# A change to a kernel

A Trainium2 kernel in raw Bass. Each change is traced through the code before it is run; then its result is given, and at the end why.

## The inputs

From the reference program:

~~~python
D_MODEL = 1024
BATCH = 1
SEQ = 256
DEPTH = 2
DEC_BATCH = 8
DEC_SEQ = 1
PAST_LEN = 2048
PAGE_SIZE = 128
D_MIX = D_MODEL
D_CONV = D_MIX // 2
D_LRU = D_MIX - D_CONV
N_LRU_HEADS = 8
LRU_HEAD_DIM = D_LRU // N_LRU_HEADS
SHORT_CONV_W = 3
LRU_CONV_W = 4
LRU_C = 8.0
D_IN = 3 * D_CONV + 2 * D_LRU
N_MEM = 256
N_MEM_HEADS = 4
MEM_HEAD_DIM = D_MODEL // N_MEM_HEADS
D_FF = 2816
N_EXPERTS = 8
TOP_K = 2
D_FF_EXPERT = 1408
N_DENSE = (DEPTH + 1) // 2
N_MOE = DEPTH // 2
EPS = 1e-6
kernel_name = 'hybrid_shortconv_rglru_xattn_moe_step'
~~~

The reference program's inputs, by name, type and shape:

~~~text
x_prompt: float32 [1, 256, 1024]
x_sample: float32 [8, 1, 1024]
state_shortconv: float32 [2, 8, 2, 512]
state_lru_conv: float32 [2, 8, 3, 512]
state_lru_h: float32 [2, 8, 512]
cache_mem_k: float32 [2, 8, 256, 4, 256]
cache_mem_v: float32 [2, 8, 256, 4, 256]
mem_prompt: float32 [1, 256, 1024]
norm_mix: float32 [2, 1024]
w_in: float32 [2, 1024, 2560]
w_short_conv: float32 [2, 3, 512]
w_lru_conv: float32 [2, 4, 512]
b_lru_conv: float32 [2, 512]
w_lru_a: float32 [2, 8, 64, 64]
b_lru_a: float32 [2, 512]
w_lru_x: float32 [2, 8, 64, 64]
b_lru_x: float32 [2, 512]
lru_lambda: float32 [2, 512]
norm_conv_out: float32 [2, 512]
norm_lru_out: float32 [2, 512]
w_mix_out: float32 [2, 1024, 1024]
norm_xattn: float32 [2, 1024]
norm_mem: float32 [2, 1024]
w_q: float32 [2, 1024, 1024]
w_k: float32 [2, 1024, 1024]
w_v: float32 [2, 1024, 1024]
w_o: float32 [2, 1024, 1024]
norm_ffn: float32 [2, 1024]
w_ff_gate: float32 [1, 1024, 2816]
w_ff_up: float32 [1, 1024, 2816]
w_ff_down: float32 [1, 2816, 1024]
w_router: float32 [1, 1024, 8]
w_moe_gate: float32 [1, 8, 1024, 1408]
w_moe_up: float32 [1, 8, 1024, 1408]
w_moe_down: float32 [1, 8, 1408, 1024]
norm_final: float32 [1024]
~~~

## The kernel

This version passes the check below. Parts that the changes do not touch are left out, as marked.

~~~python
import concourse.bass as bass
from concourse import mybir
from contextlib import ExitStack
import numpy as np
D = 1024
KT = D // 128
SEQ, DEC = 256, 8
T = SEQ + DEC
DEPTH = 2
G = 4
NZ = 20
MEM = 256
# ... lines 13 to 15 left out
E, FE = 8, 1408
FET = FE // 128
EPS = 1e-6
AREA = 20800
# ... lines 20 to 22 left out
GQ, DQ = 352, 256
TT = ((0, 128), (128, 128), (256, 8))
PAIR_CHUNKS = 24
# ... lines 26 to 31 stand in the diff
LAYER0 = (0, LAYER_CHUNKS + FFN_CHUNKS)
GU0, DOWN0 = LAYER_CHUNKS, LAYER_CHUNKS + 22
MOE0 = LAYER0[1] + LAYER_CHUNKS
# ... lines 35 to 46 left out
PK = {}
_at = 0
for _k, _n in _w.items():
    PK[_k] = _at
# ... lines 51 to 54 left out
def build(nc, x_in, mem_in, pk_in, dense_in, gu_in, down_in, moe_in, lru_in, router_in, cache_in,
# ... lines 56 to 58 left out
    ALU, ACT, AX = mybir.AluOpType, mybir.ActivationFunctionType, mybir.AxisListType
    ctx = ExitStack()
    with ctx:
        def sb(name, shape, dt=f32):
            return ctx.enter_context(nc.sbuf_tensor(name, shape, dt))
        def sem(name):
            return ctx.enter_context(nc.semaphore(name))
# ... lines 66 to 69 left out
        a_hi = sb("a_hi", [128, KT, T], f32r)
        a_lo = sb("a_lo", [128, KT, T], f32r)
        pk = sb("pk", [128, DEPTH, NPK])
        ones = sb("ones", [128, 128])
        ident = sb("ident", [128, 128])
        epsb = sb("epsb", [128, 1])
        warm = sb("warm", [128, 1])
        sml = sb("sml", [128, G, NOC])
        nsp = sb("nsp", [128, DEPTH, 2, G])
        spt = sb("spt", [128, 4, DEPTH, G])
        rt = sb("rt", [128, T])
        rstd = sb("rstd", [128, T])
# ... lines 82 to 84 left out
        base = probe - AREA * 4
        def at(name, offset, shape, dt=f32):
            size = int(np.prod(shape[1:])) * (2 if dt == bf16 else 4)
            assert offset + size <= AREA * 4, name
            return nc.alloc_sbuf_tensor_at(name, shape, dt, offset=base + offset)
# ... lines 90 to 99 left out
        sq = at("sq", 40960, [128, KT, T])
# ... lines 101 to 103 left out
        hf = at("hf", 71040, [128, KT, T])
# ... lines 105 to 111 left out
        o_s = at("o_s", 75008, [128, D])
        h_hi = at("h_hi", 24576, [128, FFT, T], f32r)
# ... lines 114 to 121 stand in the diff
        xg_lo = at("xg_lo", 32768, [128, KT, 256], f32r)
        oh = at("oh", 40960, [128, 3, 256], f32r)
        oht = at("oht", 44032, [128, 2, T], f32r)
        sgm = at("sgm", 46144, [128, 2, GQ])
# ... lines 126 to 132 stand in the diff
        top = at("top", 34688, [128, 3, 8])
        topi = at("topi", 34784, [128, 3, 8], u32)
        topf = at("topf", 34880, [128, 3, 8])
        m1 = at("m1", 80576, [128, 3, E])
        m2 = at("m2", 80672, [128, 3, E])
        msk = at("msk", 35168, [128, 3, E], bf16)
        gt = at("gt", 80768, [128, 3, 4])
        tri = at("tri", 35296, [128, 128], bf16)
# ... lines 141 to 146 stand in the diff
        cnt_i = at("cnt_i", 80512, [128, 8], i32)
        gs = at("gs", 80544, [128, 2])
        ps = ctx.enter_context(nc.psum_tensor("ps", [128, 8, 512], f32))
        raw_full = [sem(f"raw_full{i}") for i in range(RAWS)]
        spare_full = [sem(f"spare_full{i}") for i in range(2)]
        hi_done, lo_done, pe_done, evac = sem("hi_done"), sem("lo_done"), sem("pe_done"), sem("evac")
# ... lines 153 to 155 left out
        consts, dve_c = sem("consts"), sem("dve_chain")
        n_sq, n_ss, n_rt, n_h, n_hi, n_lo = (sem(n) for n in (
            "norm_squares", "norm_sum", "norm_root", "norm_scaled", "norm_hi", "norm_lo"))
# ... lines 159 to 167 left out
        comb_ready, sp_ready = sem("combine_weights"), sem("softplus_ready")
        n_fold, pool_c, iu_done, sc_done = (sem(n) for n in (
            "norm_squares_folded", "pool_chain", "lru_gated_input", "short_conv_done"))
        cache_used, zeros, cx_done = sem("cache_used"), sem("masks_zeroed"), sem("short_conv_input")
        silu_done, ff_h = sem("silu_done"), sem("ff_h_ready")
        tk_mm, tk_cp, wr_ready, lg_mm, lg_cp, lt_mm, rk_in, rk_mm, route = (sem(n) for n in (
            "tok_major_mm", "tok_major_copied", "router_split", "logits_mm", "logits_copied", "logits_t_mm",
# ... lines 175 to 182 stand in the diff
        class Chain:
            def __init__(self, eng, s):
                self.eng, self.sem, self.n, self.off = eng, s, 0, 0
            def __call__(self, ins):
                ins.then_inc(self.sem, 1)
# ... lines 188 to 194 stand in the diff
            return buf[:, 4 * e + q, 0:DQ]
# ... lines 196 to 209 stand in the diff
        @block.sync
        def _(sp):
# ... lines 212 to 269 left out
            for j in range(2):
                sp.wait_ge(n_h, nh_of("fin", 4 * j + 4))
                sp.dma_start(y_out[:, 4 * j:4 * j + 4], hf[:, 4 * j:4 * j + 4]).then_inc(s_y, 16)
            sp.wait_ge(s_y, 32)
# ... lines 274 to 290 stand in the diff
                fold_chain.wait()
                pool.tensor_tensor(buf[:, 0], buf[:, 0], buf[:, 1], ALU.add).then_inc(n_fold, 1)
            pool.memset(ones[:], 1.0).then_inc(consts, 1)
            pool.memset(ident[:], 0.0).then_inc(consts, 1)
# ... lines 295 to 298 left out
            for l in range(DEPTH):
# ... lines 300 to 327 left out
                if l == DEPTH - 1:
# ... lines 329 to 332 left out
                    pool.memset(wr_hi[:].bitcast(f32), 0.0).then_inc(consts, 1)
                    pool.memset(wr_lo[:].bitcast(f32), 0.0).then_inc(consts, 1)
# ... lines 335 to 349 stand in the diff
            def hi(off, k, s):
# ... lines 351 to 357 left out
            def step(off, k, body=None, first=False):
                if not first:
                    hi(off, k + 2, 0)
                if body:
                    body()
                if first:
                    hi(off, k + 2, 0)
                hi(off, k + 2, 1)
            def load_table(function):
                act.activation(warm[:], epsb[:], function)
            def square(dst, src):
                act.activation(dst, src, ACT.Square).then_inc(n_sq, 1)
            def root(name, scale):
                w = MEM if name == "mem" else T
                act.wait_ge(n_ss, order[name] + 1)
                act.activation(rt[:, 0:w], ps[:, 4, 0:w], ACT.Sqrt, bias=epsb[:, 0:1], scale=scale).then_inc(n_rt, 1)
            def norm_hi(name, src, dst, ks=range(0, KT, 2)):
                for k in ks:
                    act.wait_ge(n_h, nh_of(name, k + 2))
                    act.activation(dst[:, k:k + 2], src(k), ACT.Copy).then_inc(n_hi, 1)
            def of(buf):
                return lambda k: buf[:, k:k + 2]
            def x_square(k, j, buf):
                def body():
                    act.wait_ge(evac, k + 1)
                    square(buf[:, 2 * j:2 * j + 2], x[:, 2 * j:2 * j + 2])
                return body
# ... lines 385 to 402 left out
            for l in range(DEPTH):
# ... lines 404 to 409 left out
                    def body():
                        for t in (t0, t0 + 1):
                            act.wait_ge(gates_mm, G * l + t + 1)
                            act.activation(rg[:, t], ps[:, 4 + 2 * (t % 2), 0:T], ACT.Sigmoid,
                                           bias=P[:, PK["b_a"] + t:PK["b_a"] + t + 1]).then_inc(gates_act, 1)
                            act.activation(ig[:, t], ps[:, 5 + 2 * (t % 2), 0:T], ACT.Sigmoid,
                                           bias=P[:, PK["b_x"] + t:PK["b_x"] + t + 1]).then_inc(gates_act, 1)
# ... lines 417 to 480 left out
                for g in range(2):
                    act.activation(a_hi[:, :, SEQ + 4 * g:SEQ + 4 * g + 4], sample_out(g), ACT.Copy).then_inc(at_hi, 1)
# ... lines 483 to 498 stand in the diff
                        def body():
                            act.wait_ge(pe_done, off * 2 + (2 * k + 2))
                            act.wait_ge(evac, off + (k - 1))
                            act.activation(sg[k % 2][:], ps[:, 2 * (k % 2), 0:T], ACT.Silu).then_inc(silu_done, 1)
                        return body
                    with act.Fori(0, 5) as i:
                        for u in range(RAWS):
                            step(i * RAWS, GU0 + u, silu(i * RAWS, GU0 + u))
                    for k in range(GU0 + 20, GU0 + 22):
# ... lines 508 to 529 stand in the diff
                with act.Fori(0, 4) as p:
                    it = r * 4 + p
                    off = r * 96 + p * 24
                    def hidden_hi(e):
                        for b in range(3):
                            w = 512 if b < 2 else 384
                            act.wait_ge(hx_mm, it * 6 + (3 * e + b + 1))
                            act.activation(hx_hi[e][:, 4 * b:4 * b + w // 128].rearrange("p a c -> p (a c)"),
                                           ps[:, 4 + b, 0:w], ACT.Copy).then_inc(hx_h, 1)
                    for e in range(2):
                        for q in range(4):
                            k = MOE0 + 8 * e + 2 * q
# ... lines 542 to 548 stand in the diff
                            step(off, k + 1)
                    for e in range(2):
                        for q in range(4):
# ... lines 552 to 559 stand in the diff
                                    hidden_hi(1)
# ... lines 561 to 569 left out
        def _(dve):
            chain = Chain(dve, dve_c)
            def col(l, name, i):
                c = PK[name] + i
                return pk[:, l, c:c + 1]
            def lo(off, k, s):
                c, w = halves(k)[s]
                m = 2 * k + s
                dve.wait_ge(hi_done, off * 2 + (m + 1))
                dve.tensor_tensor(wlo[m % 4][:, 0:w], raw[:, k % RAWS, c:c + w], whi[m % 4][:, 0:w].bitcast(f32),
                                  ALU.subtract).then_inc(lo_done, 1)
# ... lines 581 to 606 left out
            def norm(name, gain, l):
                root_reciprocal(name)
                if name != "fin":
                    dve.wait_ge(n_lo, pair_of(name, 0))
                for k in range(KT):
                    dve.scalar_tensor_tensor(out=hf[:, k], in0=x[:, k], scalar=col(l, gain, k), in1=rstd[:],
                                             op0=ALU.mult, op1=ALU.mult).then_inc(n_h, 1)
                    if k in (3, 5, 7) and name != "fin":
                        j = (k - 3) // 2
                        lo_pair(name, j, hf[:, 2 * j:2 * j + 2], a_hi, a_lo)
                if name != "fin":
                    lo_pair(name, 3, hf[:, 6:8], a_hi, a_lo)
# ... lines 619 to 665 left out
            for l in range(DEPTH):
# ... lines 667 to 839 left out
                for g in range(2):
                    c = SEQ + 4 * g
                    dve.tensor_tensor(a_lo[:, :, c:c + 4], sample_out(g), a_hi[:, :, c:c + 4].bitcast(f32),
                                      ALU.subtract).then_inc(at_lo, 1)
# ... lines 844 to 854 stand in the diff
                        chain.wait()
# ... lines 856 to 861 stand in the diff
                    dve.wait_ge(s_kv, 32)
                    dve.wait_ge(n_lo, pair_of("m1", 4))
# ... lines 864 to 884 left out
                    for j in range(8):
                        k = DOWN0 + j
# ... lines 887 to 896 stand in the diff
                chain(dve.max(top[:, i], lt[:, i]))
# ... lines 898 to 904 stand in the diff
            numbers = iot[:, 0:E].unsqueeze(1).to_broadcast([128, 3, E])
            for c, m in ((0, m1), (1, m2)):
                chain(dve.tensor_tensor(m[:], numbers, topf[:, :, c:c + 1].to_broadcast([128, 3, E]), ALU.is_equal))
            chain.wait()
            for m in (m1, m2):
# ... lines 910 to 915 stand in the diff
            chain.wait()
            chain(dve.tensor_reduce(cnt[:, 0:1], ps[:, 3, 0:E], AX.X, ALU.max))
# ... lines 918 to 921 left out
            def one_hots(n):
                for i in range(3):
                    for e in range(2):
                        c = slice(2 * n + e, 2 * n + e + 1) if isinstance(n, int) else bass.ds(n * 2 + e, 1)
                        ins = dve.tensor_scalar(oh[:, i, 128 * e:128 * e + 128], iot[:], rks[:, i, c], None,
                                                ALU.is_equal)
# ... lines 928 to 942 stand in the diff
            chain(dve.reciprocal(gt[:, :, 3], gt[:, :, 2]))
# ... lines 944 to 946 left out
            chain(dve.tensor_tensor(m1[:], m1[:], gt[:, :, 3:4].to_broadcast([128, 3, E]), ALU.mult))
# ... lines 948 to 955 stand in the diff
                with dve.Fori(0, 4) as p:
                    it = r * 4 + p
                    off = r * 96 + p * 24
                    def hidden_lo(e):
                        for b in range(3):
                            w = 512 if b < 2 else 384
                            dve.wait_ge(hx_h, it * 6 + (3 * e + b + 1))
                            dve.tensor_tensor(hx_lo[e][:, 4 * b:4 * b + w // 128].rearrange("p a c -> p (a c)"),
# ... lines 964 to 969 stand in the diff
                            dve.tensor_tensor(x[:, f], x[:, f], ps[:, 4 + f % 4, 0:T], ALU.add).then_inc(scat_add, 1)
# ... lines 971 to 993 stand in the diff
                    for e in range(2):
# ... lines 995 to 1010 left out
        def _(pe):
            def mm3(out, w_hi, w_lo, m_hi_, m_lo_, first, last):
                pe.matmul(out, w_hi, m_hi_, start=first, stop=False)
                pe.matmul(out, w_hi, m_lo_, start=False, stop=False)
                return pe.matmul(out, w_lo, m_hi_, start=False, stop=last)
# ... lines 1016 to 1031 left out
                def body(k, s):
                    for i in range(KT):
                        if beside and s == 0 and i == 4:
                            beside()
                        last = slab(k, s, i, m_h, m_l, w)
                    return last
# ... lines 1038 to 1075 left out
            def folded_sum(name, src):
                pe.wait_ge(n_fold, FOLDED.index(name) + 1)
                pe.wait_ge(n_rt, order[name])
                pe.matmul(ps[:, 4, 0:T], ones[:], src[:, 0], start=True, stop=False)
                pe.wait_ge(n_sq, sq_of(name, 4))
                pe.matmul(ps[:, 4, 0:T], ones[:], src[:, 6], start=False, stop=False)
                pe.matmul(ps[:, 4, 0:T], ones[:], src[:, 7], start=False, stop=True).then_inc(n_ss, 1)
            def group_sum(name, src):
# ... lines 1084 to 1089 stand in the diff
            for l in range(DEPTH):
                L = LAYER0[l]
# ... lines 1092 to 1100 left out
                    def body(k, s):
                        if s == 1:
                            fn()
                        return values(k, s)
# ... lines 1105 to 1222 left out
                pe.wait_ge(at_lo, 6 * l + 6)
# ... lines 1224 to 1289 stand in the diff
            with pe.Fori(0, rounds) as r:
                with pe.Fori(0, 4) as p:
                    it = r * 4 + p
                    off = r * 96 + p * 24
# ... lines 1294 to 1305 stand in the diff
                        return last
# ... lines 1307 to 1326 left out
                    def scatter(f0, f1):
                        for f in range(f0, f1):
# ... lines 1329 to 1333 left out
                            for e in range(2):
                                for part, y in enumerate((a_hi, a_lo)):
# ... lines 1336 to 1360 stand in the diff
                        pe.wait_ge(hx_l, it * 6 + (3 * e + 3))
                        for c in range(4):
# ... lines 1363 to 1365 left out
                            if 2 <= 4 * e + c < 6:
                                if 4 * e + c == 2:
# ... lines 1368 to 1374 stand in the diff
            for j in range(4):
# ... lines 1376 to 1420 left out
    ins = dict(x_in=x_in, mem_in=mem_in, pk_in=np.stack(packs, axis=1), dense_in=np.stack(layers), gu_in=gu,
               down_in=down, moe_in=moe, lru_in=lru, router_in=router, cache_in=np.concatenate([kc, vc], axis=1))
# ... lines 1423 to 1425 left out
    ins = {f"{k}_dram": c(v) for k, v in ins.items()}
# ... lines 1427 to 1440 left out
~~~

## The check

Each version is built for the chip and then run in the instruction-level simulator with its race detector on. The run must end, and the outputs must be finite and agree with the reference within bounds. A version can fail by a data race, a semaphore race, a deadlock, NaN or inf, wrong values, a read of memory that it has not written, or a refusal by the build. The simulator fills memory that was never written with NaN and refuses most reads of bytes that still belong to an earlier tile.

## Change 1, to the kernel above

~~~diff
--- before.py
+++ after.py
@@ -26,6 +26,7 @@
 CACHES = 16
 RING_CACHES = 12
 HW = 1536
+SEL = 128 + 2 * 8 + 2
 K_A, IN, V, K_B, MIX, K_C, Q, O = 0, 2, 12, 16, 17, 21, 22, 26
 LAYER_CHUNKS = 30
 FFN_CHUNKS = 30
@@ -114,8 +115,12 @@
         h_lo = at("h_lo", 47808, [128, FFT, T], f32r)
         sg = [at(f"sg{i}", 71040 + 1056 * i, [128, T]) for i in range(2)]
         hff = [at(f"hff{i}", 73152 + 1056 * i, [128, T]) for i in range(2)]
-        ht_hi = at("ht_hi", 0, [128, 3, D], f32r)
-        ht_lo = at("ht_lo", 12288, [128, 3, D], f32r)
+        xb = at("xb", 49408, [128, 2, KT, T], f32r)
+        xb_hi, xb_lo = xb[:, 0], xb[:, 1]
+        xs = at("xs", 66304, [128, KT, 2 * DEC], f32r)
+        ht = at("ht", 0, [128, 2, 2, D], f32r)
+        hts = at("hts", 16384, [128, D], f32r)
+        sel = at("sel", 20480, [128, 3, SEL], f32r)
         wr_hi = at("wr_hi", 24576, [128, KT, 128], f32r)
         wr_lo = at("wr_lo", 28672, [128, KT, 128], f32r)
         xg_hi = at("xg_hi", 24576, [128, KT, 256], f32r)
@@ -126,7 +131,7 @@
         hm = at("hm", 48960, [128, FE])
         hx_hi, hx_lo = ([at(f"{nm}{e}", 54592 + 5632 * (2 * e + part), [128, FET, 128], f32r) for e in range(2)]
                         for part, nm in enumerate(("hx_hi", "hx_lo")))
-        lg = at("lg", 32768, [128, T])
+        lg = at("lg", 36448, [128, T + DEC])
         rw = at("rw", 33824, [128, KT, E])
         iot_i = at("iot_i", 34080, [128, 128], i32)
         lt = at("lt", 34592, [128, 3, E])
@@ -141,6 +146,11 @@
         one_b = at("one_b", 35552, [128, 128], bf16)
         cnt = at("cnt", 80832, [128, 8])
         valid = at("valid", 35840, [128, 3, E])
+        one_8 = at("one_8", 35936, [128, 128], bf16)
+        tri_8 = at("tri_8", 36192, [128, 128], bf16)
+        rtk = at("rtk", 80864, [128, 3])
+        rsk = at("rsk", 80896, [128, 3])
+        rs = at("rs", 80928, [128, 2])
         iot = at("iot", 79488, [128, 128])
         comb = at("comb", 80000, [128, 3, E + 2])
         rk = at("rk", 80128, [128, 3, 4, E])
@@ -175,8 +185,10 @@
             "rank_in", "rank_mm", "routed"))
         g_in, g_exp, sp_in, sp_exp, ya_done, gs_cp = (sem(n) for n in (
             "gate_diff", "gate_exp", "softplus_in", "softplus_exp", "ya_ready", "slot_gate_ready"))
-        oh_ready, ga_mm, ga_hi, ga_lo, oht_mm, oht_cp, gs_mm = (sem(n) for n in (
-            "onehot_ready", "gather_mm", "gather_hi", "gather_lo", "onehot_t_mm", "onehot_t_ready", "slot_gate_mm"))
+        oh_ready, ga_mm, ga_hi, ga_lo, oht_mm, oht_cp = (sem(n) for n in (
+            "onehot_ready", "gather_mm", "gather_hi", "gather_lo", "onehot_t_mm", "onehot_t_ready"))
+        xb_h, xb_l, xs_cp, tok_ss, tok_rt, sel_id = (sem(n) for n in (
+            "ffn_in_hi", "ffn_in_lo", "ffn_in_samples", "token_sums", "token_roots", "slot_select_ident"))
         m_silu, hx_mm, hx_h, hx_l, y_h, scat_mm, scat_add = (sem(n) for n in (
             "moe_silu", "moe_ht_mm", "moe_ht_hi", "moe_ht_lo", "moe_y_hi", "scatter_mm",
             "scatter_added"))
@@ -188,7 +200,8 @@
                 self.n += 1
             def wait(self):
                 self.eng.wait_ge(self.sem, self.n + self.off)
-        NORMS = ["mem", "mix0", "co0", "lo0", "xattn0", "ffn0", "mix1", "co1", "lo1", "xattn1", "ffn1", "fin"]
+        SQUARED = ["mem", "mix0", "co0", "lo0", "xattn0", "ffn0", "mix1", "co1", "lo1", "xattn1", "ffn1", "fin"]
+        NORMS = [name for name in SQUARED if name != "ffn1"]
         order = {name: i for i, name in enumerate(NORMS)}
         FOLDED = ["co0", "lo0", "xattn0", "ffn0", "mix1", "co1", "lo1", "xattn1", "ffn1"]
         def y_part(buf, e, q):
@@ -196,14 +209,14 @@
         def sample_out(g):
             return ps[:, 0:2, :].rearrange("p a (k c) -> p (a k) c", c=128)[:, :, 4 * g:4 * g + 100:33]
         block = ctx.enter_context(nc.Block())
-        SPLITS = ["m0", "mix0", "g0", "xattn0", "ffn0", "m1", "mix1", "g1", "xattn1", "ffn1", "fin"]
+        SPLITS = ["m0", "mix0", "g0", "xattn0", "ffn0", "m1", "mix1", "g1", "xattn1", "fin"]
         def nh_of(name, k):
             return KT * SPLITS.index(name) + k
         def pair_of(name, k):
             return 4 * SPLITS.index(name) + k
         def sq_of(name, k):
             n = 0
-            for q in NORMS:
+            for q in SQUARED:
                 if q == name:
                     return n + k
                 n += 1 if q[:2] in ("co", "lo") else 4
@@ -274,17 +287,19 @@
         @block.gpsimd
         def _(pool):
             fold_chain = Chain(pool, pool_c)
+            def fold_step(name, buf, j):
+                pool.wait_ge(n_sq, sq_of(name, j + 1))
+                fold_chain(pool.tensor_tensor(buf[:, 2 * j], buf[:, 2 * j], buf[:, 2 * j + 1], ALU.add))
+                fold_chain.wait()
+                if j:
+                    ins = pool.tensor_tensor(buf[:, 0], buf[:, 0], buf[:, 2 * j], ALU.add)
+                    if j == 1:
+                        fold_chain(ins)
+                    else:
+                        ins.then_inc(n_fold, 1)
             def fold(name, buf):
                 for j in range(3):
-                    pool.wait_ge(n_sq, sq_of(name, j + 1))
-                    fold_chain(pool.tensor_tensor(buf[:, 2 * j], buf[:, 2 * j], buf[:, 2 * j + 1], ALU.add))
-                    fold_chain.wait()
-                    if j:
-                        ins = pool.tensor_tensor(buf[:, 0], buf[:, 0], buf[:, 2 * j], ALU.add)
-                        if j == 1:
-                            fold_chain(ins)
-                        else:
-                            ins.then_inc(n_fold, 1)
+                    fold_step(name, buf, j)
             def fold_group(name, buf):
                 pool.wait_ge(n_sq, sq_of(name, 1))
                 fold_chain(pool.tensor_tensor(buf[:, 0:2], buf[:, 0:2], buf[:, 2:4], ALU.add))
@@ -335,15 +350,29 @@
                     pool.iota(iot_i[:], pattern=[[1, 128]], base=0, channel_multiplier=0).then_inc(consts, 1)
                     pool.memset(one_b[:], 1.0).then_inc(consts, 1)
                     pool.memset(valid[:], 1.0).then_inc(consts, 1)
-                    pool.memset(ht_hi[:, 2].bitcast(f32), 0.0).then_inc(consts, 1)
-                    pool.memset(ht_lo[:, 2].bitcast(f32), 0.0).then_inc(consts, 1)
+                    pool.memset(hts[:].bitcast(f32), 0.0).then_inc(consts, 1)
+                    pool.memset(sel[:].bitcast(f32), 0.0).then_inc(consts, 1)
                     pool.wait_ge(consts, 11)
-                    pool.affine_select(out=valid[:, 2], in_=valid[:, 2], compare_op=ALU.is_gt, fill=0.0, base=DEC,
+                    pool.affine_select(out=valid[:, 2], in_=valid[:, 2], compare_op=ALU.is_gt, fill=0.0, base=2 * DEC,
                                        pattern=[[0, E]], channel_multiplier=-1).then_inc(consts, 1)
+                    pool.affine_select(out=one_8[:], in_=one_b[:], compare_op=ALU.is_gt, fill=0.0, base=DEC,
+                                       pattern=[[0, 128]], channel_multiplier=-1).then_inc(consts, 1)
+                    pool.affine_select(out=tri_8[:].rearrange("p (a c) -> p a c", c=DEC),
+                                       in_=one_b[:].rearrange("p (a c) -> p a c", c=DEC), compare_op=ALU.is_gt,
+                                       fill=0.0, base=0, pattern=[[0, 128 // DEC], [1, DEC]],
+                                       channel_multiplier=-1).then_inc(consts, 1)
                     pool.affine_select(out=tri[:], in_=one_b[:], compare_op=ALU.is_gt, fill=0.0, base=0,
                                        pattern=[[1, 128]], channel_multiplier=-1).then_inc(consts, 1)
-                fold(f"ffn{l}", sq)
-                if l == 0:
+                if l:
+                    for j in range(4):
+                        pool.wait_ge(xb_l, 2 * j + 2)
+                        pool.tensor_copy(xs[:, 2 * j:2 * j + 2].rearrange("p k (h c) -> p k h c", h=2),
+                                         xb[:, :, 2 * j:2 * j + 2, SEQ:T].rearrange("p h k c -> p k h c"))\
+                            .then_inc(xs_cp, 1)
+                        if j:
+                            fold_step("ffn1", sq, j - 1)
+                else:
+                    fold(f"ffn{l}", sq)
                     fold("mix1", sq_d)
         @block.scalar
         def _(act):
@@ -483,16 +512,41 @@
                 load_table(ACT.Sqrt)
                 hi(0, L + O + 1, 0)
                 hi(0, L + O + 1, 1)
-                for j in range(4):
-                    if j < 3 or l == 0:
-                        step(0, L + O + j, x_square(L + O + j, j, sq))
-                    else:
-                        x_square(L + O + 3, 3, sq)()
-                root(f"ffn{l}", 1.0 / D)
-                norm_hi(f"ffn{l}", of(hf), a_hi)
+                def ffn_in(j):
+                    def body():
+                        act.wait_ge(evac, L + O + j + 1)
+                        for k in (2 * j, 2 * j + 1):
+                            act.activation(xb_hi[:, k], x[:, k], ACT.Copy,
+                                           scale=P[:, PK["g_ffn"] + k:PK["g_ffn"] + k + 1]).then_inc(xb_h, 1)
+                        square(sq[:, 2 * j:2 * j + 2], x[:, 2 * j:2 * j + 2])
+                        if j:
+                            token_major(j - 1)
+                    return body
+                def token_major(j):
+                    c = slice(256 * j, 256 * j + 256)
+                    for t in range(2):
+                        act.wait_ge(tk_mm, 3 * j + t + 1)
+                        act.activation(ht[:, t, :, c], ps[:, 4 + t, :].rearrange("p (h c) -> p h c", h=2),
+                                       ACT.Copy).then_inc(tk_cp, 1)
+                    act.wait_ge(tk_mm, 3 * j + 3)
+                    act.activation(hts[0:2 * DEC, c], ps[0:2 * DEC, 6, 0:256], ACT.Copy).then_inc(tk_cp, 1)
                 if l:
+                    for j in range(3):
+                        step(0, L + O + j, ffn_in(j))
+                    ffn_in(3)()
+                    token_major(3)
+                    act.wait_ge(tok_ss, 1)
+                    act.activation(rtk[:, 0:2], ps[:, 0, 0:4].rearrange("p (t c) -> p t c", c=2)[:, :, 0], ACT.Sqrt,
+                                   bias=epsb[:, 0:1], scale=1.0 / D).then_inc(tok_rt, 1)
+                    act.activation(rtk[0:DEC, 2:3], ps[0:DEC, 0, 4:5], ACT.Sqrt, bias=epsb[0:DEC, 0:1],
+                                   scale=1.0 / D).then_inc(tok_rt, 1)
+                    load_table(ACT.Exp)
                     step(0, L + O + 3)
                 if l == 0:
+                    for j in range(4):
+                        step(0, L + O + j, x_square(L + O + j, j, sq))
+                    root(f"ffn{l}", 1.0 / D)
+                    norm_hi(f"ffn{l}", of(hf), a_hi)
                     norm_hi("m1", lambda k: hf[:, k:k + 2, 0:MEM], m_hi)
                     act.wait_ge(n_lo, pair_of("m1", 4))
                     def silu(off, k):
@@ -508,22 +562,15 @@
                         step(0, k, silu(0, k))
                     for j in range(8):
                         step(0, DOWN0 + j, x_square(DOWN0 + j, j // 2, sq_d) if j % 2 else None)
-            for i in range(6):
-                t, half = i // 2, i % 2
-                w = TT[t][1]
-                for part, dst in enumerate((ht_hi, ht_lo)):
-                    act.wait_ge(tk_mm, 2 * i + part + 1)
-                    act.activation(dst[0:w, t, half * 512:half * 512 + 512], ps[0:w, 4 + 2 * (i % 2) + part, :],
-                                   ACT.Copy).then_inc(tk_cp, 1)
             def gather_hi(n, gs=range(4)):
                 for g in gs:
-                    act.wait_ge(ga_mm, n * 8 + (2 * g + 1))
-                    act.activation(xg_hi[:, 2 * g:2 * g + 2, :], ps[:, 4 + 2 * (g % 2), :].rearrange(
+                    act.wait_ge(ga_mm, n * 4 + (g + 1))
+                    act.activation(xg_hi[:, 2 * g:2 * g + 2, :], ps[:, 4 + g, :].rearrange(
                         "p (a c) -> p a c", a=2), ACT.Copy).then_inc(ga_hi, 1)
-            gather_hi(0)
             act.wait_ge(g_in, 1)
             act.activation(gt[:, :, 1], gt[:, :, 0], ACT.Exp).then_inc(g_exp, 1)
             load_table(ACT.Silu)
+            gather_hi(0)
             act.wait_ge(route, 1)
             rounds = act.value_load(cnt_i[0:1, 0:1], min_val=1, max_val=3)
             with act.Fori(0, rounds) as r:
@@ -542,7 +589,10 @@
                             def silu_q():
                                 act.wait_ge(pe_done, off * 2 + (2 * k + 2))
                                 act.wait_ge(evac, off + (k - 2))
-                                act.activation(sgm[:, q % 2], ps[:, k % 4, 0:GQ], ACT.Silu).then_inc(m_silu, 1)
+                                if e == 0 and q == 0:
+                                    act.wait_ge(gs_cp, it + 1)
+                                act.activation(sgm[:, q % 2], ps[:, k % 4, 0:GQ], ACT.Silu,
+                                               scale=rs[:, e:e + 1]).then_inc(m_silu, 1)
                                 if e and q == 0:
                                     hidden_hi(0)
                             step(off, k, silu_q)
@@ -552,8 +602,6 @@
                             k = MOE0 + 16 + 4 * e + q
                             def scaled_hi():
                                 act.wait_ge(pe_done, off * 2 + (2 * k + 2))
-                                if e == 0 and q == 0:
-                                    act.wait_ge(gs_cp, it + 1)
                                 act.activation(y_part(a_hi, e, q), ps[:, k % 4, 0:DQ], ACT.Copy,
                                                scale=gs[:, e:e + 1]).then_inc(y_h, 1)
                                 if e == 0 and q == 0:
@@ -844,11 +892,17 @@
                 lo(0, L + O, 1)
                 for s in range(2):
                     lo(0, L + O + 1, s)
+                def ffn_in(j):
+                    for k in (2 * j, 2 * j + 1):
+                        dve.wait_ge(xb_h, k + 1)
+                        dve.scalar_tensor_tensor(out=xb_lo[:, k], in0=x[:, k], scalar=col(l, "g_ffn", k),
+                                                 in1=xb_hi[:, k].bitcast(f32), op0=ALU.mult,
+                                                 op1=ALU.subtract).then_inc(xb_l, 1)
                 for j in range(4):
                     step(0, L + O + j, lambda: add_x(L + O + j, j),
-                         (lambda: norm("ffn1", "g_ffn", l)) if l and j == 3 else None, late=bool(l) and j == 3)
+                         (lambda: ffn_in(j)) if l else None, split=not l or j < 3)
                     if l and j == 1:
-                        dve.wait_ge(consts, 13)
+                        dve.wait_ge(consts, 15)
                         dve.wait_ge(s_rw, 16)
                         chain(dve.tensor_copy(wr_hi[:, :, 0:E], rw[:]))
                         chain(dve.tensor_copy(iot[:], iot_i[:]))
@@ -856,6 +910,9 @@
                         dve.tensor_tensor(wr_lo[:, :, 0:E], rw[:], wr_hi[:, :, 0:E].bitcast(f32),
                                           ALU.subtract).then_inc(wr_ready, 1)
                         dve.memset(lt[:], 0.0).then_inc(scat_add, 1)
+                        for t in range(2):
+                            chain(dve.tensor_copy(sel[:, t, 0:128], ident[:]))
+                        dve.tensor_copy(sel[0:DEC, 2, 0:128], ident[0:DEC]).then_inc(sel_id, 1)
                 if l == 0:
                     norm("ffn0", "g_ffn", 0)
                     mem_operand(1)
@@ -887,10 +944,11 @@
                         step(0, k, lambda: dve.tensor_tensor(x[:, j, :], x[:, j, :], ps[:, 2 * (k % 2), 0:T], ALU.add))
             dve.wait_ge(scat_add, 1)
             dve.wait_ge(lg_mm, 1)
-            dve.tensor_copy(lg[0:E], ps[0:E, 0, 0:T]).then_inc(lg_cp, 1)
+            chain(dve.tensor_copy(lg[0:E, 0:T], ps[0:E, 7, 0:T]))
+            dve.tensor_copy(lg[0:E, T:T + DEC], ps[0:E, 7, SEQ:T]).then_inc(lg_cp, 1)
             dve.wait_ge(lt_mm, 1)
             chain.wait()
-            for i, (c0, w) in enumerate(TT):
+            for i, w in enumerate((128, 128, 2 * DEC)):
                 chain(dve.tensor_copy(lt[0:w, i], ps[0:w, 1, i * E:(i + 1) * E]))
             chain.wait()
             for i in range(3):
@@ -898,7 +956,7 @@
             chain.wait()
             for i in range(3):
                 chain(dve.max_index(topi[:, i], top[:, i], lt[:, i]))
-            dve.tensor_tensor(gt[:, :, 0], top[:, :, 1], top[:, :, 0], ALU.subtract).then_inc(g_in, 1)
+            chain(dve.tensor_tensor(gt[:, :, 2], top[:, :, 1], top[:, :, 0], ALU.subtract))
             chain.wait()
             chain(dve.tensor_copy(topf[:], topi[:]))
             chain.wait()
@@ -910,6 +968,12 @@
                 chain(dve.tensor_tensor(m[:], m[:], valid[:], ALU.mult))
             chain.wait()
             dve.tensor_tensor(msk[:], m1[:], m2[:], ALU.add).then_inc(rk_in, 1)
+            dve.wait_ge(tok_rt, 2)
+            chain(dve.reciprocal(rsk[:, 0:2], rtk[:, 0:2]))
+            chain(dve.reciprocal(rsk[0:DEC, 2:3], rtk[0:DEC, 2:3]))
+            chain.wait()
+            chain(dve.tensor_tensor(gt[:, 0:2, 0], gt[:, 0:2, 2], rsk[:, 0:2], ALU.mult))
+            dve.tensor_tensor(gt[0:DEC, 2, 0:1], gt[0:DEC, 2, 2:3], rsk[0:DEC, 2:3], ALU.mult).then_inc(g_in, 1)
             dve.wait_ge(rk_mm, 1)
             chain(dve.scalar_tensor_tensor(out=rk[:, :, 3], in0=ps[:, 2, 0:3 * E].rearrange("p (i e) -> p i e", i=3),
                                            scalar=1.0, in1=msk[:], op0=ALU.add, op1=ALU.mult))
@@ -928,15 +992,15 @@
                 ins.then_inc(oh_ready, 1)
             def gather_lo(n, gs=range(4)):
                 for g in gs:
-                    dve.wait_ge(ga_mm, n * 8 + (2 * g + 2))
-                    dve.tensor_copy(xg_lo[:, 2 * g:2 * g + 2, :],
-                                    ps[:, 5 + 2 * (g % 2), :].rearrange("p (a c) -> p a c", a=2)).then_inc(ga_lo, 1)
+                    dve.wait_ge(ga_hi, n * 4 + (g + 1))
+                    dve.tensor_tensor(xg_lo[:, 2 * g:2 * g + 2, :],
+                                      ps[:, 4 + g, :].rearrange("p (a c) -> p a c", a=2),
+                                      xg_hi[:, 2 * g:2 * g + 2, :].bitcast(f32), ALU.subtract).then_inc(ga_lo, 1)
             one_hots(0)
             chain(dve.tensor_scalar(cnt[:, 1:2], cnt[:, 0:1], 128.5, 1.0, ALU.is_gt, ALU.add))
             chain(dve.tensor_scalar(cnt[:, 2:3], cnt[:, 0:1], 256.5, None, ALU.is_gt))
             chain.wait()
             dve.tensor_tensor(cnt_i[:, 0:1], cnt[:, 1:2], cnt[:, 2:3], ALU.add).then_inc(route, 1)
-            gather_lo(0)
             dve.wait_ge(g_exp, 1)
             chain(dve.tensor_scalar(gt[:, :, 2], gt[:, :, 1], 1.0, None, ALU.add))
             chain.wait()
@@ -948,8 +1012,25 @@
             chain(dve.tensor_tensor(m2[:], m2[:], gt[:, :, 2:3].to_broadcast([128, 3, E]), ALU.mult))
             chain.wait()
             chain(dve.tensor_tensor(comb[:, :, 0:E], m1[:], m2[:], ALU.add))
-            chain.wait()
-            dve.tensor_copy(comb[:, :, E:E + 2], comb[:, :, 0:2]).then_inc(comb_ready, 1)
+            gather_lo(0, (0,))
+            chain.wait()
+            dve.wait_ge(sel_id, 1)
+            for w, i in ((128, slice(0, 2)), (DEC, slice(2, 3))):
+                hi, lw = sel[0:w, i, 128:128 + E], sel[0:w, i, 128 + E:128 + 2 * E]
+                chain(dve.tensor_copy(hi, comb[0:w, i, 0:E]))
+                chain(dve.tensor_copy(sel[0:w, i, 128 + 2 * E], rsk[0:w, i]))
+                chain.wait()
+                chain(dve.tensor_tensor(lw, comb[0:w, i, 0:E], hi.bitcast(f32), ALU.subtract))
+                ins = dve.tensor_tensor(sel[0:w, i, 129 + 2 * E], rsk[0:w, i], sel[0:w, i, 128 + 2 * E].bitcast(f32),
+                                        ALU.subtract)
+                if w == DEC:
+                    chain.wait()
+                    ins.then_inc(comb_ready, 1)
+                else:
+                    chain(ins)
+            gather_lo(0, range(1, 4))
+            lo(0, MOE0 + 1, 0)
+            lo(0, MOE0 + 1, 1)
             dve.wait_ge(route, 1)
             rounds = dve.value_load(cnt_i[0:1, 0:1], min_val=1, max_val=3)
             with dve.Fori(0, rounds) as r:
@@ -964,6 +1045,18 @@
                                               ps[:, 4 + b, 0:w],
                                               hx_hi[e][:, 4 * b:4 * b + w // 128].rearrange("p a c -> p (a c)")
                                               .bitcast(f32), ALU.subtract).then_inc(hx_l, 1)
+                    def slot_values():
+                        dve.wait_ge(oht_mm, it + 1)
+                        for u in range(2):
+                            got = ps[:, 6 + u, 0:3 * SEL].rearrange("p (i c) -> p i c", c=SEL)
+                            pair = got[:, :, 128:128 + 2 * E].rearrange("p i (h c) -> p i h c", c=E)
+                            dve.tensor_reduce(gs[:, u:u + 1], pair[:, :, :, bass.ds(p * 2 + u, 1)], AX.XYZ, ALU.add)
+                            ins = dve.tensor_reduce(rs[:, u:u + 1], got[:, :, 128 + 2 * E:SEL], AX.XY, ALU.add)
+                        ins.then_inc(gs_cp, 1)
+                        for u in range(2):
+                            got = ps[:, 6 + u, 0:3 * SEL].rearrange("p (i c) -> p i c", c=SEL)
+                            dve.tensor_copy(oht[:, u, 0:SEQ].rearrange("p (i c) -> p i c", c=128), got[:, 0:2, 0:128])
+                            dve.tensor_copy(oht[:, u, SEQ:T], got[:, 2, 0:DEC]).then_inc(oht_cp, 1)
                     def scattered(f0, f1):
                         for f in range(f0, f1):
                             dve.wait_ge(scat_mm, it * 8 + (f + 1))
@@ -971,23 +1064,18 @@
                     for e in range(2):
                         for q in range(4):
                             k = MOE0 + 8 * e + 2 * q
+                            if e == 0 and q == 0:
+                                slot_values()
                             lo(off, k + 2, 0)
                             lo(off, k + 2, 1)
                             lo(off, k + 3, 0)
                             dve.wait_ge(m_silu, it * 8 + (4 * e + q + 1))
                             dve.wait_ge(pe_done, off * 2 + (2 * k + 4))
-                            dve.tensor_tensor(hm[:, q * GQ:(q + 1) * GQ], sgm[:, q % 2], ps[:, (k + 1) % 4, 0:GQ],
-                                              ALU.mult).then_inc(evac, 2)
+                            dve.scalar_tensor_tensor(out=hm[:, q * GQ:(q + 1) * GQ], in0=ps[:, (k + 1) % 4, 0:GQ],
+                                                     scalar=rs[:, e:e + 1], in1=sgm[:, q % 2], op0=ALU.mult,
+                                                     op1=ALU.mult).then_inc(evac, 2)
                             lo(off, k + 3, 1)
                             if e == 0 and q == 0:
-                                for u in range(2):
-                                    dve.wait_ge(oht_mm, it * 2 + (u + 1))
-                                    dve.tensor_copy(oht[:, u], ps[:, 6 + u, 0:T]).then_inc(oht_cp, 1)
-                                dve.wait_ge(gs_mm, it + 1)
-                                for u in range(2):
-                                    ins = dve.tensor_copy(gs[:, u:u + 1],
-                                                          ps[:, 4, bass.ds(p * 2 + ((E + 2) * u + u), 1)])
-                                ins.then_inc(gs_cp, 1)
                                 one_hots(it + 1)
                             if e and q == 0:
                                 hidden_lo(0)
@@ -1084,6 +1172,31 @@
                 pe.wait_ge(n_fold, FOLDED.index(name) + 1)
                 pe.wait_ge(n_rt, order[name])
                 pe.matmul(ps[:, 4, 0:T], ones[:], src[:, 0], start=True, stop=True).then_inc(n_ss, 1)
+            def logits(j):
+                if j == 0:
+                    pe.wait_ge(wr_ready, 1)
+                pe.wait_ge(xb_l, 2 * j + 2)
+                for i in (2 * j, 2 * j + 1):
+                    last = mm3(ps[:, 7, 0:T], wr_hi[:, i], wr_lo[:, i], xb_hi[:, i], xb_lo[:, i], i == 0, i == KT - 1)
+                if j == 3:
+                    last.then_inc(lg_mm, 1)
+            def token_major(j):
+                if j:
+                    pe.wait_ge(tk_cp, 3 * j)
+                else:
+                    pe.wait_ge(n_rt, order["xattn1"] + 1)
+                for t in range(2):
+                    c = slice(128 * t, 128 * t + 128)
+                    for part, src in enumerate((xb_hi, xb_lo)):
+                        for a in range(2):
+                            last = pe.transpose(ps[:, 4 + t, 256 * part + 128 * a:256 * part + 128 * a + 128],
+                                                src[:, 2 * j + a, c].bitcast(f32), ident[:])
+                    last.then_inc(tk_mm, 1)
+                pe.wait_ge(xs_cp, j + 1)
+                for a in range(2):
+                    last = pe.transpose(ps[0:2 * DEC, 6, 128 * a:128 * a + 128], xs[:, 2 * j + a].bitcast(f32),
+                                        ident[:])
+                last.then_inc(tk_mm, 1)
             pe.wait_ge(consts, 4)
             for j in range(4):
                 sum_pair("mem", sq, j, w=MEM)
@@ -1224,66 +1337,51 @@
                 chunk(0, L + O, by_a)
                 for j in range(1, 4):
                     chunk(0, L + O + j, by_a)
-                folded_sum(f"ffn{l}", sq)
+                    if l:
+                        logits(j - 1)
+                        token_major(j - 1)
                 if l == 0:
+                    folded_sum(f"ffn{l}", sq)
                     first_chunk(GU0, "ffn0", a_hi, a_lo, T)
                     chunks(GU0 + 1, 20, by_a)
                     chunk(0, GU0 + 21, by_a)
                     for j in range(8):
                         chunk(0, DOWN0 + j, down)
-            pe.wait_ge(wr_ready, 1)
+            logits(3)
+            token_major(3)
+            pe.wait_ge(lg_cp, 1)
             pe.wait_ge(evac, MOE0)
-            for i in range(KT):
-                if i % 2 == 0:
-                    pe.wait_ge(n_lo, pair_of("ffn1", i // 2 + 1))
-                last = mm3(ps[:, 0, 0:T], wr_hi[:, i], wr_lo[:, i], a_hi[:, i], a_lo[:, i], i == 0, i == KT - 1)
-            last.then_inc(lg_mm, 1)
-            def token_major(i):
-                t, half = i // 2, i % 2
-                c0, w = TT[t]
-                if i >= 2:
-                    pe.wait_ge(tk_cp, 2 * i - 2)
-                else:
-                    pe.wait_ge(n_rt, order["ffn1"] + 1)
-                for part, src in enumerate((a_hi, a_lo)):
-                    for f in range(4):
-                        last = pe.transpose(ps[0:w, 4 + 2 * (i % 2) + part, f * 128:f * 128 + 128],
-                                            src[:, 4 * half + f, c0:c0 + w].bitcast(f32), ident[:])
-                    last.then_inc(tk_mm, 1)
-            token_major(0)
-            pe.wait_ge(lg_cp, 1)
+            for i, w in enumerate((128, 128, 2 * DEC)):
+                last = pe.transpose(ps[0:w, 1, i * E:(i + 1) * E], lg[0:E, 128 * i:128 * i + w], ident[0:E, 0:E])
+            last.then_inc(lt_mm, 1)
+            pe.wait_ge(n_fold, FOLDED.index("ffn1") + 1)
+            pe.wait_ge(n_sq, sq_of("ffn1", 4))
             for i, (c0, w) in enumerate(TT):
-                last = pe.transpose(ps[0:w, 1, i * E:(i + 1) * E], lg[0:E, c0:c0 + w], ident[0:E, 0:E])
-            last.then_inc(lt_mm, 1)
-            for i in range(1, 4):
-                token_major(i)
+                for n, f in enumerate((0, 6, 7)):
+                    last = pe.matmul(ps[0:w, 0, 2 * i:2 * i + 2], sq[:, f, c0:c0 + w], ones[:, 0:2], start=n == 0,
+                                     stop=n == 2)
+            last.then_inc(tok_ss, 1)
             pe.wait_ge(rk_in, 1)
             for i in range(3):
                 for j in range(i + 1):
-                    pe.matmul(ps[:, 2, i * E:(i + 1) * E], tri[:] if j == i else one_b[:], msk[:, j],
-                              start=j == 0, stop=j == i)
+                    below = (tri_8 if i == 2 else tri) if j == i else one_b
+                    pe.matmul(ps[:, 2, i * E:(i + 1) * E], below[:], msk[:, j], start=j == 0, stop=j == i)
             for j in range(3):
-                last = pe.matmul(ps[:, 3, 0:E], one_b[:], msk[:, j], start=j == 0, stop=j == 2)
+                last = pe.matmul(ps[:, 3, 0:E], (one_8 if j == 2 else one_b)[:], msk[:, j], start=j == 0, stop=j == 2)
             last.then_inc(rk_mm, 1)
-            token_major(4)
-            token_major(5)
             pe.wait_ge(tk_cp, 12)
-            ohf = oh[:].bitcast(f32)
             def gather(n, gs=range(4)):
                 for g in gs:
                     if g == 0:
                         pe.wait_ge(oh_ready, n + 1)
-                    if g >= 2:
-                        pe.wait_ge(ga_hi, n * 4 + (g - 1))
-                        pe.wait_ge(ga_lo, n * 4 + (g - 1))
-                    for part, src in enumerate((ht_hi, ht_lo)):
-                        for a in range(2):
-                            f = 2 * g + a
-                            for i in range(3):
-                                last = pe.matmul(ps[:, 4 + 2 * (g % 2) + part, a * 256:a * 256 + 256],
-                                                 src[:, i, f * 128:f * 128 + 128], oh[:, i, :],
-                                                 start=i == 0, stop=i == 2)
-                        last.then_inc(ga_mm, 1)
+                    for a in range(2):
+                        f = slice((2 * g + a) * 128, (2 * g + a) * 128 + 128)
+                        out = ps[:, 4 + g, a * 256:a * 256 + 256]
+                        for part in range(2):
+                            for i in range(2):
+                                pe.matmul(out, ht[:, i, part, f], oh[:, i, :], start=i == 0 and part == 0, stop=False)
+                        last = pe.matmul(out, hts[:, f], oh[:, 2, :], start=False, stop=True)
+                    last.then_inc(ga_mm, 1)
             gather(0)
             pe.wait_ge(route, 1)
             rounds = pe.value_load(cnt_i[0:1, 0:1], min_val=1, max_val=3)
@@ -1294,12 +1392,25 @@
                     def expert_chunk(k, body, e):
                         pe.wait_ge(evac, off + (k - 3))
                         for s in range(2):
+                            if k == MOE0 and s:
+                                slots()
                             pe.wait_ge(lo_done, off * 2 + (2 * k + s + 1))
                             body(k, s, e).then_inc(pe_done, 1)
+                    def slots():
+                        pe.wait_ge(comb_ready, 1)
+                        pe.wait_ge(scat_add, it * 8 + 1)
+                        pe.wait_ge(ga_lo, it * 4 + 4)
+                        for u in range(2):
+                            for i in range(3):
+                                last = pe.matmul(ps[:, 6 + u, i * SEL:i * SEL + SEL], oh[:, i, 128 * u:128 * u + 128],
+                                                 sel[:, i], start=i == 0, stop=i == 2, skip_group_check=True)
+                        last.then_inc(oht_mm, 1)
                     def gate_up(k, s, e):
                         h = (2 * k + s) % 4
                         t = slice(128 * e, 128 * e + 128)
                         for i in range(4 * s, 4 * s + 4):
+                            if k == MOE0 and i % 2 == 0:
+                                pe.wait_ge(ga_lo, it * 4 + (i // 2 + 1))
                             w = slice((i - 4 * s) * GQ, (i - 4 * s + 1) * GQ)
                             last = mm3(ps[:, k % 4, 0:GQ], xg_hi[:, i, t], xg_lo[:, i, t], whi[h][:, w],
                                        wlo[h][:, w], i == 0, i == KT - 1)
@@ -1336,25 +1447,9 @@
                                     last = pe.matmul(ps[:, 4 + f % 4, 0:T], y_part(y, e, f // 2)[:, w], oht[:, e],
                                                      start=e == 0 and part == 0, stop=e == 1 and part == 1)
                             last.then_inc(scat_mm, 1)
-                    pe.wait_ge(ga_hi, it * 4 + 4)
-                    pe.wait_ge(ga_lo, it * 4 + 4)
                     for e in range(2):
                         for c in range(8):
                             expert_chunk(MOE0 + 8 * e + c, gate_up, e)
-                            if e == 0 and c == 0:
-                                pe.wait_ge(comb_ready, 1)
-                                pe.wait_ge(scat_add, it * 8 + 1)
-                                for u in range(2):
-                                    for i in range(3):
-                                        last = pe.transpose(ps[:, 6 + u, i * 128:i * 128 + 128],
-                                                            ohf[:, i, 128 * u:128 * u + 128], ident[:])
-                                    last.then_inc(oht_mm, 1)
-                                for u in range(2):
-                                    for i in range(3):
-                                        last = pe.matmul(ps[:, 4, (E + 2) * u:(E + 2) * u + E + 2],
-                                                         ohf[:, i, 128 * u:128 * u + 128], comb[:, i],
-                                                         start=i == 0, stop=i == 2)
-                                last.then_inc(gs_mm, 1)
                             if e and c == 0:
                                 turn(0)
                     for e in range(2):
@@ -1368,7 +1463,6 @@
                                     pe.wait_ge(hx_l, it * 6 + 6)
                                 gather(it + 1, (4 * e + c - 2,))
                             if e and c == 2:
-                                pe.wait_ge(ga_hi, it * 4 + 8)
                                 pe.wait_ge(ga_lo, it * 4 + 8)
                                 scatter(0, 4)
                     scatter(4, 8)
~~~

### Trace

1. The diff, in order.
- `SEL` = 128+16+2 = 146.
- SBUF: `ht_hi/ht_lo` become `xb`, `xs`, `ht`, `hts`, `sel`. `lg` moves and widens. `one_8`, `tri_8`, `rtk`, `rsk`, `rs` are new.
- Semaphores: `gs_mm` goes. `xb_h`, `xb_l`, `xs_cp`, `tok_ss`, `tok_rt`, `sel_id` come. `ffn1` leaves `NORMS` and `SPLITS` but stays in `SQUARED`.
- Pool: `fold_step`, new zero fills, two more selects, `xs` copies.
- ACT: `ffn_in`, `token_major` inside the O steps; roots per token; `gather_hi(0)` moved; SiLU scaled by `rs`.
- DVE: `ffn_in`, `split=`, `consts` 15, `sel`, two logits copies, gate difference scaled, `gather_lo` from one bank, explicit `lo(0, MOE0 + 1, ...)`, `slot_values`.
- PE: `logits(j)` and `token_major(j)` between O chunks (banks 7, 4, 5, 6), token sums in bank 0, one-bank gathers, `slots()` in banks 6, 7.

2. Addresses. `ht` 0..16384, `hts` ..20480, `sel` 20480..22232 (3*146*4 = 1752), `wr_hi` from 24576. `one_8` 35936..36192, `tri_8` ..36448, `lg` 36448..37536 (272*4). `xb` 49408..66304, `xs` ..66816, `hf` 71040. `rtk` 80864..80876, `rsk` 80896..80908, `rs` 80928..80936, under 83200. Printed neighbours that are live together do not collide. `hts` is zeroed earlier in layer 1 over bytes whose older users are in left-out lines; that stays open.

3. Sample rows. `xs` puts hi in columns 0..7 and lo in 8..15, so `hts` rows 0..7 and 8..15 hold hi and lo. `lg[0:E, T:T+DEC]` repeats the sample logits, `valid` keeps rows below 16, `tri_8` selects p < (column mod 8), and `one_8` counts rows below 8 once. Rows p and p+8 get one rank, and the gather adds hi to lo. The arithmetic closes.

4. `consts`. The two old `ht` fills are replaced by two, so `pool.wait_ge(consts, 11)` still fits. Four selects follow: 15, matching `dve.wait_ge(consts, 15)`.

5. O steps of layer 1, by hand. Write O for L+O. ACT has issued both halves of chunk O+1 before the loop.
- ACT `step(0, L + O + 0, ffn_in(0))`: hi(O+2,0); wait `evac` O+1; `xb_h` 1, 2; squares; no `token_major`; hi(O+2,1).
- DVE step 0 adds x and raises `xb_l` to 2. Pool then raises `xs_cp` to 1.
- PE runs chunk O, chunk O+1, then `logits(0)`.

Nothing blocks ACT or DVE in trip 0.

6. Trip 1 on ACT: `step` issues `hi(off, k + 2, 0)` = hi(O+3,0), then `body()`, then `hi(off, k + 2, 1)` = hi(O+3,1). The body waits `evac` O+2, raises `xb_h` to 4, squares, and runs `if j: token_major(j - 1)`, that is `act.wait_ge(tk_mm, 1)`. Hence hi(O+3,1) is not issued until `tk_mm` is 1.

7. Who raises `tk_mm` to 1? Only PE `token_major(0)`. It comes after `logits(0)` in `if l: logits(j - 1); token_major(j - 1)`. `logits(0)` begins with `pe.wait_ge(wr_ready, 1)`. That wait stands ahead of the transposes in PE's instruction stream, so `tk_mm` stays 0 until `wr_ready` is 1.

8. Who raises `wr_ready`? The one printed increment is DVE's `dve.tensor_tensor(wr_lo[:, :, 0:E], ...).then_inc(wr_ready, 1)`, under `if l and j == 1:`, which follows the whole call of `step(0, L + O + 1, ...)`. Question: does that call include the split of half (O+3,1)? The body of DVE's `step` is left out, so the halves must be counted from outside it. Before the loop DVE has done `lo(0, L + O, 1)` and both halves of O+1. After the loop the first explicit halves are `lo(0, MOE0 + 1, 0)` and `(…, 1)`, with MOE0+1 = O+5 because O is chunk 26 of 30. Then the expert loop begins at MOE0+2. So the loop covers O+2, O+3 and O+4, six halves, and the steps with `split` true are exactly j = 0, 1, 2: two halves each, k+2 as on ACT. Step 1 therefore holds (O+3,0) and (O+3,1).

9. `lo` of (O+3,1) does `dve.wait_ge(hi_done, off * 2 + (m + 1))` with m = 2(O+3)+1, so it needs ACT's hi of the same half. The waits are:
- DVE in step 1 waits for hi(O+3,1) from ACT.
- ACT waits in `token_major(0)` for `tk_mm` ≥ 1 from PE.
- PE waits in `logits(0)` for `wr_ready` ≥ 1 from DVE.
- DVE issues `wr_ready` only after step 1.

Could the position of `ffn_in(1)` inside DVE's step break this? Its `xb_h` 3 and 4 are raised before ACT's `token_major(0)`, so it can complete, but the half is still inside the call and `wr_ready` still after it. The cycle holds on every schedule. The old code had no PE wait on `wr_ready` before the O chunks were over, and no ACT wait on PE's token-major work inside the steps.

10. Pool cannot break the ring: its `xs` copy for j = 0 needs only `xb_l` 2, and it writes neither `wr_ready` nor `tk_mm`. PE's `xs_cp` wait is met.

11. Later places, briefly. In `gt`, the difference is now written as `gt[0:DEC, 2, 0:1]` for the third token block, while ACT still reads `gt[:, :, 0]` on 128 partitions. Rows 8..127 of that column have no printed writer under that name. This is a possible second fault (a never-written read), and it lies after the ring.

12. `slots()`: 3*146 = 438 fp32 fits a 512-column bank, and each of three column groups starts and finishes before the next, so clearing the bank's written bits harms no open sum. In the gathers the `a` halves likewise run one after the other. `slot_values` frees banks 6, 7 by `oht_cp`.

13. Weighing: the circular wait DVE → ACT → PE → DVE in layer 1 is certain and comes before routing, so before the `gt` read. No printed operand breaks a build rule. The forecast is a deadlock around chunk O+3's second half.

Verdict before the run: it deadlocks (chance of passing: 6 in 100).

### Result

The version deadlocked.

~~~text
DeadlockException: Deadlock detected!
simulate(): machine quiescent with 16 timeline(s) still parked — deadlock:
  core 0 I-1656: parked on SemWait { wait: SyncWait { sync_type: semaphore, id: 164, ant_name: Some("tok_major_mm"), wait_mode: sem_ge_imm, wait_value: Some(1), wait_reg: None }, receive_overhead_ns: 8 }
  core 0 I-3220: parked on SemWait { wait: SyncWait { sync_type: semaphore, id: 106, ant_name: Some("hi_done"), wait_mode: sem_ge_imm, wait_value: Some(180), wait_reg: None }, receive_overhead_ns: 7 }
  core 0 I-439: parked on SemWait { wait: SyncWait { sync_type: semaphore, id: 107, ant_name: Some("lo_done"), wait_mode: sem_ge_imm, wait_value: Some(180), wait_reg: None }, receive_overhead_ns: 0 }
  core 0 I-7735: parked on SemWait { wait: SyncWait { sync_type: semaphore, id: 166, ant_name: Some("router_split"), wait_mode: sem_ge_imm, wait_value: Some(1), wait_reg: None }, receive_overhead_ns: 12 }
  core 0 I-955: parked on SemWait { wait: SyncWait { sync_type: semaphore, id: 186, ant_name: Some("ffn_in_lo"), wait_mode: sem_ge_imm, wait_value: Some(6), wait_reg: None }, receive_overhead_ns: 35 }
[cut]
~~~

## Trying a fix

Steps 6 to 9: ACT parks on tok_major_mm 1, DVE on hi_done 180 (half (O+3,1)), PE on router_split 1. Pool's ffn_in_lo 6 shows its fills done. Transposing before logits(0) needs its own xb_l wait. Step 11's gap in gt is filled too; the message is cut.

~~~diff
--- before.py
+++ after.py
@@ -958,4 +958,5 @@
                 chain(dve.max_index(topi[:, i], top[:, i], lt[:, i]))
             chain(dve.tensor_tensor(gt[:, :, 2], top[:, :, 1], top[:, :, 0], ALU.subtract))
+            chain(dve.tensor_tensor(gt[:, :, 0], top[:, :, 1], top[:, :, 0], ALU.subtract))
             chain.wait()
             chain(dve.tensor_copy(topf[:], topi[:]))
@@ -1186,4 +1187,5 @@
                 else:
                     pe.wait_ge(n_rt, order["xattn1"] + 1)
+                pe.wait_ge(xb_l, 2 * j + 2)
                 for t in range(2):
                     c = slice(128 * t, 128 * t + 128)
@@ -1339,6 +1341,6 @@
                     chunk(0, L + O + j, by_a)
                     if l:
+                        token_major(j - 1)
                         logits(j - 1)
-                        token_major(j - 1)
                 if l == 0:
                     folded_sum(f"ffn{l}", sq)
~~~

PE now raises tk_mm 3 without wr_ready, so ACT issues hi(O+3,1), DVE leaves step 1 and logits(0) proceeds. The hts zero fill still precedes ACT's copy, through xs_cp. The gt write is ordered by the chain waits. Risk remains in older readers of ht's bytes in left-out lines, now written before wr_ready, and in routing code that the deadlock kept from running. A pass is more likely than not. Chance of passing: 70 in 100.

The patched version failed with a data race.

~~~text
RaceCondition: Single-core race (core 0)
WRITE(warm) without proper synchronization with prior op WRITE(warm) which is Activation instruction #379, but this WRITE is only synchronized with Activation instructions through #378.
Prior Instruction I-1697 : ACT Activation out=[dt.float32@warm_set:[[1, 128], [1, 1]]] in=[dt.float32@epsb_set:[[1, 128], [1, 1]], 0, 1, 0] func=ActivationFunctionType.Exp 
Current Instruction I-1705 : ACT Activation out=[dt.float32@warm_set:[[1, 128], [1, 1]]] in=[dt.float32@epsb_set:[[1, 128], [1, 1]], 0, 1, 0] func=ActivationFunctionType.Silu 
~~~

### A second try, on top of the first

The ring of waits is gone; a fault that it hid now shows. Instruction #379 is the change's load_table(ACT.Exp), which writes warm and raises no semaphore. I-1705, load_table(ACT.Silu), writes warm again. The last wait between them is g_in 1: DVE raised it after tok_rt 2, hence only through the root in front of the Exp load, #378. The halves of step(0, L + O + 3) and the Exp of gt come later, but ACT waits on nothing that follows them. Moving the load behind gather_hi(0) would not do: DVE's printed path to oh_ready asks for nothing of ACT after tok_rt. A repair can order ACT after the Exp load; a wait on g_exp, raised by its own next Exp, does so. The earlier load_table(ACT.Sqrt) lies in front of that root and drew no report.

~~~diff
--- before.py
+++ after.py
@@ -570,4 +570,5 @@
             act.wait_ge(g_in, 1)
             act.activation(gt[:, :, 1], gt[:, :, 0], ACT.Exp).then_inc(g_exp, 1)
+            act.wait_ge(g_exp, 1)
             load_table(ACT.Silu)
             gather_hi(0)
~~~

The increment of g_exp comes from an ACT instruction later than #379, so the wait covers both it and the write of warm before the Silu load. ACT raises the count itself just before, so no new ring can form, and DVE's wait on g_exp 1 is unaffected. The remaining risk is the routing and expert loop, not yet reached by a check: its bank reuse and slot reads recount clean on printed lines. Chance of passing: 77 in 100.

The patched version passed the check.

The run confirms that the order of waits and both writes of `warm` now satisfy the check; it was not run on a chip. The patch cures both faults and keeps the change. It adds two orders: ACT finishes its `Exp` of `gt` before the Silu load, and each `logits(j - 1)` follows its transposes. For j below 3, the `xb_l` wait in `token_major(j)` stands in for the one in `logits(j)`, which no longer comes before the transposes. The added `gt` write was not tested alone, so the run does not show that it is needed. In ACT's stream `load_table(ACT.Sqrt)` stands before the roots, so the wait for `g_in` covers that write of `warm` too. The check asks for no other change.

## Why change 1 failed

The rule comes from the code: each engine's stream stops at an unmet wait. The Trainium skill's hang page names unsatisfiable waits as a cause, so a chip would hang too. Before the change, PE's wait for `wr_ready` stood after all the O chunks.

The second rule, from the race report: two ACT writes of one address need a wait or an explicit drain that covers the first. Before the change no Exp load stood between the roots and the Silu load. No printed line reads `warm`, so this race need not spoil values on a chip, and the wait on `g_exp` need not change them.

The trace in hindsight. Steps 6 to 9 decided it, and they hold. Step 12 is false on `slots()`: its three column groups do not each start, since `start=i == 0` holds only for the first. That start clears the written bits of the whole bank, so the two later matmuls, on other columns and without a start, find them clear and overwrite; the sums are still right, and the verdict did not rest on it.

Step 8 inferred the halves in DVE's `step` from counts outside it, as its body is left out; `hi_done` 180 confirms half (L+O+3, 1). The wait for `ffn_in_lo` 6 shows that Pool had passed 4, so `ffn_in(1)` came before the blocked half, the point step 9 left open.

The trace passed over the new `load_table(ACT.Exp)`, whose write of `warm` was the fault behind the ring. Step 11's doubt, rows 8..127 of `gt[:, 2, 0]` without a printed writer, was never run by itself: the failing version stopped before that read, and both tries write the whole column first. Step 2's open doubt about the bytes under `hts` is not separately reported; the patched version keeps that placement and passes the check.

To carry over. When an engine gets a new wait in the middle of its work, follow that wait to the instruction that meets it, and then every wait in front of that instruction; none may lead back to work that the first engine still holds back. Here `wr_ready` could be raised before the `lo` that needed ACT's held-back half, or PE could transpose before waiting for it. Then check that an added write without a semaphore, such as a table load, is covered by a wait before the next access to the same bytes.
